# A change to a kernel

A Trainium2 kernel in raw Bass. Each change is traced through the code before it is run; then its result is given, and at the end why.

## The inputs

From the reference program:

~~~python
D_MODEL = 1024
BATCH = 1
SEQ = 256
DEPTH = 2
HEAD_DIM = 64
FOX_HEADS = 4
SB_HEADS = 4
MLA_HEADS = 4
MLA_Q_RANK = 256
MLA_KV_RANK = 128
MLA_NOPE_DIM = 64
MLA_ROPE_DIM = 32
MLA_V_DIM = 128
ROPE_THETA = 10000.0
BLOCK_Q = 128
FOX_W = FOX_HEADS * HEAD_DIM
SB_W = SB_HEADS * HEAD_DIM
MLA_W = MLA_HEADS * MLA_V_DIM
MIX_W = FOX_W + SB_W + MLA_W
IN_SPLITS = (FOX_W, FOX_W, FOX_W, FOX_HEADS, SB_W, SB_W, SB_W, MLA_Q_RANK, MLA_KV_RANK, MLA_ROPE_DIM)
IN_W = sum(IN_SPLITS)
PEER_HEADS = 8
PEER_NKEYS = 128
PEER_EXPERTS = PEER_NKEYS * PEER_NKEYS
PEER_QDIM = 128
PEER_TOPK = 16
TOKEN_CHUNK = 128
PLE_DIM = 256
EPS = 1e-6
kernel_name = "hymba_fox_stickbreak_mla_peer_trunk"
_drawn_inputs = setup_inputs
def setup_inputs(seed: int = 0) -> dict:
    key = jax.random.key(seed)
    ks = jax.random.split(key, 24)
    f32 = jnp.float32
    def normal(k, shape, scale):
        return jax.random.normal(k, shape, f32) * scale
    def gain(k, shape):
        return 1.0 + 0.02 * jax.random.normal(k, shape, f32)
    return {
        "x": normal(ks[0], (BATCH, SEQ, D_MODEL), 1.0),
        "p": normal(ks[1], (DEPTH, BATCH, SEQ, PLE_DIM), 1.0),
        "positions": jnp.broadcast_to(jnp.arange(SEQ, dtype=jnp.int32), (BATCH, SEQ)),
        "norm_mix_g": gain(ks[2], (DEPTH, D_MODEL)),
        "w_in": normal(ks[3], (DEPTH, D_MODEL, IN_W), D_MODEL ** -0.5),
        "b_forget": jax.random.uniform(ks[4], (DEPTH, FOX_HEADS), f32, 1.0, 5.0),
        "mla_q_norm_g": gain(ks[5], (DEPTH, MLA_Q_RANK)),
        "w_uq": normal(ks[6], (DEPTH, MLA_Q_RANK, MLA_HEADS * (MLA_NOPE_DIM + MLA_ROPE_DIM)), MLA_Q_RANK ** -0.5),
        "mla_kv_norm_g": gain(ks[7], (DEPTH, MLA_KV_RANK)),
        "w_ukv": normal(ks[8], (DEPTH, MLA_KV_RANK, MLA_HEADS * (MLA_NOPE_DIM + MLA_V_DIM)), MLA_KV_RANK ** -0.5),
        "mix_out_norm_g": gain(ks[9], (DEPTH, MIX_W)),
        "w_o": normal(ks[10], (DEPTH, MIX_W, D_MODEL), MIX_W ** -0.5),
        "norm_ffn_g": gain(ks[11], (DEPTH, D_MODEL)),
        "peer_w_query": normal(ks[12], (DEPTH, D_MODEL, PEER_HEADS * PEER_QDIM), D_MODEL ** -0.5),
        "peer_sub_keys": normal(ks[13], (DEPTH, PEER_HEADS, 2, PEER_NKEYS, PEER_QDIM // 2), (PEER_QDIM // 2) ** -0.5),
        "peer_u": normal(ks[14], (DEPTH, PEER_EXPERTS, D_MODEL), D_MODEL ** -0.5),
        "peer_v": normal(ks[15], (DEPTH, PEER_EXPERTS, D_MODEL), PEER_HEADS ** -0.5),
        "w_ple": normal(ks[16], (DEPTH, PLE_DIM, D_MODEL), PLE_DIM ** -0.5),
        "ple_norm_g": gain(ks[17], (DEPTH, D_MODEL)),
        "w_ple_gate": normal(ks[18], (DEPTH, D_MODEL, D_MODEL), D_MODEL ** -0.5),
        "final_norm_g": gain(ks[19], (D_MODEL,)),
    }
def setup_inputs(seed=0):
    import zlib
    import numpy as np
    out = dict(_drawn_inputs(seed))
    spreads = {}
    factors = {'mla_q_norm_g': 2.987, 'ple_norm_g': 24.427, 'final_norm_g': 8.086}
    for name, (base, spread) in spreads.items():
        noise = np.random.default_rng([zlib.crc32(name.encode()), seed]).standard_normal(out[name].shape)
        drawn = base * np.exp(spread * noise) if base else spread * noise
        out[name] = __import__('jax').numpy.asarray(drawn.astype(out[name].dtype))
    for name, factor in factors.items():
        out[name] = (out[name] * factor).astype(out[name].dtype)
    return out
~~~

## The kernel

This version passes the check below. Parts that the changes do not touch are left out, as marked.

~~~python
from contextlib import ExitStack
import numpy as np
import concourse.bass as bass
from concourse import mybir
ALU = mybir.AluOpType
ACT = mybir.ActivationFunctionType
AX_X = mybir.AxisListType.X
F32 = mybir.dt.float32
I32 = mybir.dt.int32
U32 = mybir.dt.uint32
P = 128
D = 1024
KT = D // P
SEQ, TILES, DEPTH = 256, 2, 2
STEPS = DEPTH * TILES
HEADS, HD = 4, 64
NOPE, ROPE, VD = 64, 32, 128
QK = NOPE + ROPE
QR, KVR = 256, 128
FOX_SCALE, MLA_SCALE = HD ** -0.5, QK ** -0.5
IN_W = 3 * 256 + 4 + 3 * 256 + QR + KVR + ROPE
EPS = 1e-6
PH, NKEY, TOPK = 8, 128, 16
EXPERTS = NKEY * NKEY
PAIRS = PH * TOPK
RING, GROUP = 8, 4
GROUPS = PAIRS // GROUP
WRING, WSLOT = 4, 2048
NEG = -1e30
HALF = ROPE // 2
C_ID, C_LE, C_GT, C_ONE, C_CAUSAL, C_STRICT, C_SEL, C_FREQ, C_IOTA = 0, 128, 256, 384, 512, 640, 768, 1280, 1296
C_W = 1312
G_MIX, G_Q, G_KV, G_OUT, G_PLE, G_W = 0, 8, 10, 11, 19, 27
IN_LOADS = [("in", k) for k in range(KT)]
REST_LOADS = [("latent", 0)] + [("out", k) for k in range(KT // 2)] + \
             [("query", k) for k in range(KT // 2)] + [("keys", 0)]
EMBED_LOADS = [("ple", 0)] + [("gate", k) for k in range(KT // 2)]
CHUNKS, CHUNK_HEADS = 4, PH // 4
CHUNK_PAIRS = CHUNK_HEADS * TOPK
def layer_tile(s):
    return s // TILES, s % TILES
# ... lines 42 to 49 left out
class Shares:
    def __init__(self, stream, step, turns):
        self.stream, self.step, self.turns, self.n = stream, step, turns, 0
    def __call__(self):
        a = self.n * GROUPS // self.turns
        self.n += 1
        b = self.n * GROUPS // self.turns
        assert self.n <= self.turns
        self.stream(self.step, a, b)
FRONT_TURNS, LEAVE_TURNS, REST_TURNS, CHOOSE_TURNS, EMBED_TURNS = 5, 1, 13, 2 * CHUNKS, 3
def window_turns(w):
    n = 1 + (EMBED_TURNS if w >= 1 else 0)
    if w == 0:
        n += CHOOSE_TURNS - 2
    if w + 1 < STEPS:
        n += (FRONT_TURNS + LEAVE_TURNS if w >= 1 else 0) + REST_TURNS + CHOOSE_TURNS
    return n
def share_out(stream, step, a, b):
    if a % 2 and a < b:
        stream.group(step, a // 2, 1)
        a += 1
    if b - a >= 4:
        stream.loop(step, a // 2, b // 2)
        a = b // 2 * 2
    while a < b:
        stream.group(step, a // 2, a % 2)
        a += 1
class Stream:
    def __init__(self, eng, body):
        self.eng, self.body = eng, body
    def group(self, step, i, half):
        self.body(step, i, half)
    def loop(self, step, lo, hi):
        with self.eng.Fori(lo, hi) as i:
            for half in range(2):
                self.body(step, i, half)
    def __call__(self, step, a, b):
        share_out(self, step, a, b)
def walk(stream, parts):
    def nothing():
        pass
    ahead = parts["ahead"]
    parts["front"](0, ahead)
    parts["leave"](0, ahead)
    parts["rest"](0, ahead)
    parts["choose"](0, 0, ahead)
    parts["leave"](1, nothing)
    for w in range(STEPS):
        parts["begin"](w)
        turn = Shares(stream, w, window_turns(w))
        if w == 0:
            for c in range(1, CHUNKS):
                parts["choose"](0, c, turn)
        if w >= 1:
            parts["embed"](w - 1, turn)
        if w + 1 < STEPS:
            if w >= 1:
                parts["front"](w + 1, turn)
                parts["leave"](w + 1, turn)
            parts["rest"](w + 1, turn)
            for c in range(CHUNKS):
                parts["choose"](w + 1, c, turn)
        else:
            parts["finish"](0)
        assert turn.n == turn.turns - 1
        turn()
    parts["begin"](STEPS)
    parts["embed"](STEPS - 1, nothing)
    parts["finish"](1)
def trunk(nc, x, p_t, pos, gains, forget_b, ffn_g, final_g, w_in, w_latent, w_out, w_query, keys,
          rows, w_ple, w_gate, consts, out):
    with ExitStack() as ctx:
        def sb(name, shape, dt=F32):
            return ctx.enter_context(nc.sbuf_tensor(name, shape, dt))
        def sem(name):
            return ctx.enter_context(nc.semaphore(name))
# ... lines 126 to 136 left out
        fb = sb("fb", [P, DEPTH, HEADS])
# ... lines 138 to 140 left out
        posi = sb("posi", [P, TILES], I32)
# ... lines 142 to 157 left out
        F8 = sb("F8", [P, HEADS])
        FT = sb("FT", [P, SEQ])
# ... lines 160 to 179 left out
        gsum = sb("gsum", [P, 2, PH])
        gate = sb("gate", [P, 2, PAIRS])
        ids = sb("ids", [P, 2, PAIRS], I32)
        pre = sb("pre", [P, RING])
        gel = sb("gel", [P, RING])
        act_w = sb("act_w", [P, RING])
        diag = sb("diag", [P, RING, P])
        acc = ctx.enter_context(nc.psum_tensor("acc", [P, 2, 512], F32))
        bank = [ctx.enter_context(nc.psum_tensor(f"bank{i}", [P, 512], F32)) for i in range(6)]
        ident = cst[:, C_ID:C_ID + P]
# ... lines 190 to 209 left out
        small_in = sem("small_in")
# ... lines 211 to 214 left out
        dotted = sem("dotted")
        gelued = sem("gelued")
        weighted = sem("weighted")
        diag_ready = sem("diag_ready")
# ... lines 219 to 221 left out
        gate_ready = sem("gate_ready")
        dve_done = sem("dve_done")
        act_done = sem("act_done")
# ... lines 225 to 232 left out
        cum_copied = sem("cum_copied")
# ... lines 234 to 242 left out
        cum_ready = sem("cum_ready")
# ... lines 244 to 269 left out
        def leave_banks(s):
            return (bank[2], bank[3]) if s == 1 else (bank[0], bank[1])
        order = weight_order()
        block = ctx.enter_context(nc.Block())
        def wait_products(eng, kind, s, last=KT):
            eng.wait_ge(weight_used, 1 + max(n for n, (a, k, b) in enumerate(order) if (a, b) == (kind, s) and k <= last))
        def front_banks(s):
            return [acc[:, 0, :], acc[:, 1, :], acc[:, 0, :], acc[:, 1, :]] if s == 1 else [b[:, :] for b in bank[2:6]]
        def waiter(eng):
            seen = {}
            def next_of(s, n=1):
                seen[s.name] = seen.get(s.name, 0) + n
                eng.wait_ge(s, seen[s.name])
            return next_of
        @block.sync
        def _(sp):
            def load(dst, src, s):
                sp.dma_start(dst, src).then_inc(s, 16)
            load(h[:, 0, :], x[0:P, :], x_in[0])
            load(cst[:], consts, consts_in)
            load(gn[:], gains, consts_in)
            for k in range(KT):
                load(ring[:, k, 0:IN_W], w_in[0, k * P:(k + 1) * P, :], slab_in[k])
                if k == 3:
                    load(h[:, 1, :], x[P:2 * P, :], x_in[1])
            load(fb[:], forget_b.partition_broadcast(P), small_in)
            load(posi[:], pos, small_in)
            source = {
                "in": lambda l, k: w_in[l, k * P:(k + 1) * P, :],
                "latent": lambda l, k: w_latent[l],
                "out": lambda l, k: w_out[l, 2 * k * P:2 * (k + 1) * P, :].rearrange("(a p) n -> p a n", p=P),
                "query": lambda l, k: w_query[l, 2 * k * P:2 * (k + 1) * P, :].rearrange("(a p) n -> p a n", p=P),
                "gate": lambda l, k: w_gate[l, 2 * k * P:2 * (k + 1) * P, :].rearrange("(a p) n -> p a n", p=P),
                "ple": lambda l, k: w_ple[l].rearrange("(a p) n -> p a n", p=P),
                "keys": lambda l, k: keys[l],
            }
            for n, (kind, k, s) in enumerate(order):
                if n >= WRING:
                    sp.wait_ge(weight_used, n - WRING + 1)
                src = source[kind](layer_tile(s)[0], k)
                if len(src.shape) == 3:
                    dst = wring[:, n % WRING, :].rearrange("p (a n) -> p a n", a=2)
                else:
                    dst = wring[:, n % WRING, 0:src.shape[1]]
                sp.dma_start(dst, src).then_inc(weight_in[n % WRING], 16)
                if n == WRING - 1:
                    load(gffn[:], ffn_g.partition_broadcast(P), late_in)
                    load(gfin[:], final_g.partition_broadcast(P), late_in)
                    load(pT[:], p_t.rearrange("(a p) s -> p a s", p=P), late_in)
            for t in range(TILES):
                sp.wait_ge(result_ready, t + 1)
                sp.dma_start(out[t * P:(t + 1) * P, :], (y, rows_n)[t][:, :]).then_inc(stored, 16)
            sp.wait_ge(stored, 16 * TILES)
        @block.gpsimd
        def _(pool):
            for n in range(STEPS * PAIRS):
                w, k = divmod(n, PAIRS)
                if k % CHUNK_PAIRS == 0:
                    pool.wait_ge(ids_ready, n // CHUNK_PAIRS + 1)
                if n < RING:
                    pool.wait_ge(slab_used, n + 1)
                else:
                    pool.wait_ge(row_used, n - RING + 1)
                pool.indirect_dma_start(
                    out=ring[:, n % RING, :], out_offset=None, in_=rows,
                    in_offset=bass.IndirectOffsetOnAxis(ap=ids[:, w % 2, k:k + 1], axis=0),
                ).then_inc(row_in[n % RING], 16)
        @block.tensor
        def _(pe):
            next_of = waiter(pe)
            used = [0]
            def weights(ahead_by=0):
                n = used[0] + ahead_by
                pe.wait_ge(weight_in[n % WRING], 16 * (n // WRING + 1))
                return wring[:, n % WRING, :]
            def release(last):
                used[0] += 1
                last.then_inc(weight_used, 1)
            def experts(step, i, half):
                for j in range(half * GROUP, half * GROUP + GROUP):
                    pe.wait_ge(diag_ready, step * PAIRS + i * RING + j + 1)
                    for c in range(2):
                        last = pe.matmul(acc[:, c, :], diag[:, j, :], ring[:, j, D + c * 512:D + c * 512 + 512],
                                         start=False, stop=True, skip_group_check=True)
                    last.then_inc(row_used, 1)
# ... lines 355 to 364 left out
            def turn_rows(src):
                for k in range(KT):
                    last = pe.transpose(bank[k // 4][:, k % 4 * P:k % 4 * P + P], src[:, k * P:(k + 1) * P], ident)
                last.then_inc(turned, 1)
            def project(s, part, k, w, hT_s):
                b = front_banks(s)
                a, z = k == 0, k == KT - 1
                if part == 0:
                    for i in range(2):
                        for col in range(4):
                            c0 = 772 * i + col * P
                            last = pe.matmul(b[i][:, col * P:(col + 1) * P], w[:, c0:c0 + P], hT_s[:, k, :],
                                             start=(a and col == 0), stop=z, skip_group_check=True)
                else:
                    pe.matmul(b[2][:, 0:260], hT_s[:, k, :], w[:, 512:772], start=a, stop=z, skip_group_check=True)
                    pe.matmul(b[2][:, 260:420], hT_s[:, k, :], w[:, 1796:1956], start=False, stop=z, skip_group_check=True)
                    last = pe.matmul(b[3][:, :], hT_s[:, k, :], w[:, 1284:1796], start=a, stop=z, skip_group_check=True)
                return last
# ... lines 383 to 409 left out
            def front(s, turn):
# ... lines 411 to 416 left out
                for k in range(KT):
# ... lines 418 to 425 left out
                        release(last)
                    elif k == KT - 1:
                        last.then_inc(projected, 1)
                    if k % 2 and k < KT - 1:
                        turn()
                turn()
            ahead_turn = [0]
            def ahead():
                n = ahead_turn[0]
                ahead_turn[0] += 1
                if n == 2:
                    next_of(normed)
                    turn_rows(rows_n)
                first = {5: (0, 2), 6: (2, 3), 7: (3, 5), 8: (5, 6), 9: (6, 7), 10: (7, 8)}.get(n, (0, 0))
                second = {12: (0, 2), 13: (2, 3), 16: (3, 5), 18: (5, 6), 19: (6, 8)}.get(n, (0, 0))
                if n == 5:
                    next_of(hT_ready, 2)
                for k in range(*first):
                    last = project(1, 0, k, ring[:, k, :], hT_next)
                    if k == KT - 1:
                        last.then_inc(ahead_heads, 1)
                if n == 12:
                    next_of(heads_ready, 6)
                for k in range(*second):
                    project(1, 1, k, ring[:, k, :], hT_next).then_inc(slab_used, 1)
            def leave(s, turn):
                l, t = layer_tile(s)
                cum, turned_lat = leave_banks(s)
                next_of(normed)
                for k in range(3):
                    last = pe.transpose(turned_lat[:, k * P:(k + 1) * P], lat[:, k * P:(k + 1) * P], ident)
                last.then_inc(latent_turned, 1)
                turn()
                next_of(logf_ready)
                pe.matmul(cum[:, 0:HEADS], tri_le, logf[:, t, :], start=True, stop=(t == 0))
                if t:
                    pe.matmul(cum[:, 0:HEADS], ones, logf[:, 0, :], start=False, stop=True)
                last = pe.matmul(cum[0:HEADS, P:2 * P], logf[:, t, :], tri_le, start=True, stop=(t == 0))
                if t:
                    last = pe.matmul(cum[0:HEADS, P:2 * P], logf[:, 0, :], ones, start=False, stop=True)
                last.then_inc(cum_ready, 1)
            def rest(s, turn):
                l, t = layer_tile(s)
                next_of(latT_ready)
                next_of(cum_copied)
# ... lines 471 to 518 left out
                for k in range(KT // 2):
# ... lines 520 to 524 left out
                                             w[:, a * D + c * 512:a * D + c * 512 + 512],
                                             start=(first and a == 0), stop=(stop and a == 1), skip_group_check=True)
                    release(last)
                    if k == 1:
                        turn()
                turn()
                next_of(normed)
                turn_rows(xc[:, s % 2, :])
                turn()
                next_of(hT_ready, 2)
                for k in range(KT // 2):
# ... lines 536 to 540 left out
                                             start=(k == 0 and a == 0 and hd % 4 == 0),
                                             stop=(k == KT // 2 - 1 and a == 1), skip_group_check=True)
                    release(last)
                    if k == 1:
                        turn()
                turn()
                next_of(query_ready, 2)
                w = weights()
                for hp in range(2 * PH):
# ... lines 550 to 552 left out
                release(last)
            def choose(s, c, turn):
                turn()
                turn()
            def embed(s, turn):
                l, t = layer_tile(s)
                if s == 0:
                    pe.wait_ge(late_in, 48)
                w = weights()
                for c in range(2):
                    for k in range(2):
                        last = pe.matmul(bank[4 + c][:, :], pT[:, 2 * l + k, t * P:(t + 1) * P],
                                         w[:, k * D + c * 512:k * D + c * 512 + 512], start=(k == 0), stop=(k == 1))
                release(last)
                pe.wait_ge(acc_read, 2 * (s + 1))
                turn_rows(h[:, t, :])
                turn()
                next_of(hT_ready, 2)
                for c in range(2):
                    for k in range(KT // 2):
                        w = weights(k if c == 0 else 0)
                        for a in range(2):
                            last = pe.matmul(bank[2 + c][:, :], hT[:, 2 * k + a, :],
                                             w[:, a * D + c * 512:a * D + c * 512 + 512],
                                             start=(k == 0 and a == 0), stop=(k == KT // 2 - 1 and a == 1))
                        if c == 1:
                            release(last)
                        elif k == KT // 2 - 1:
                            last.then_inc(gate_half, 1)
                    turn()
            walk(Stream(pe, experts), {"front": front, "leave": leave, "rest": rest, "choose": choose, "embed": embed,
                                       "begin": begin, "finish": lambda t: None, "ahead": ahead})
        @block.scalar
        def _(act):
            next_of = waiter(act)
            def experts(step, i, half):
                j0 = half * GROUP
                cols = bass.ds(i * RING + j0, GROUP)
                act.wait_ge(dotted, step * PAIRS + i * RING + j0 + GROUP)
                act.activation(gel[:, j0:j0 + GROUP], pre[:, j0:j0 + GROUP], ACT.Gelu).then_inc(gelued, 1)
                act.wait_ge(gelued, step * GROUPS + 2 * i + half + 1)
                for j in range(j0, j0 + GROUP):
                    last = act.activation(act_w[:, j:j + 1], gate[:, step % 2, bass.ds(i * RING + j, 1)], ACT.Copy,
                                          scale=gel[:, j:j + 1])
                last.then_inc(weighted, 1)
                act.wait_ge(weighted, step * GROUPS + 2 * i + half + 1)
                for j in range(j0, j0 + GROUP):
                    act.activation(diag[:, j, :], ident, ACT.Copy, scale=act_w[:, j:j + 1]).then_inc(diag_ready, 1)
            def stream(step, a, b):
                if b > a:
                    act.wait_ge(gate_ready, step * CHUNKS + -(-b * GROUP // CHUNK_PAIRS))
                experts_stream(step, a, b)
            experts_stream = Stream(act, experts)
            def exps(s, src, slot, scale):
                l, t = layer_tile(s)
                next_of(peak_ready)
                for hd in range(HEADS):
                    act.activation(src[:, hd, 0:(t + 1) * P], src[:, hd, 0:(t + 1) * P], ACT.Exp,
                                   bias=peak[:, slot, hd:hd + 1], scale=scale,
                                   accum_out=den[:, slot, hd:hd + 1]).then_inc(probs_ready, 1)
            def copy_probsT(s):
                l, t = layer_tile(s)
                next_of(probs_turned)
                for kt in range(t + 1):
                    act.activation(probsT[:, kt, :], bank[2 + kt][:, :], ACT.Copy).then_inc(probsT_ready, 1)
            def copy_heads(s):
                l, t = layer_tile(s)
                here = slice(t * P, (t + 1) * P)
                for b, qT, kT in zip(front_banks(s), (qTf, qTs), (kTf, kTs)):
                    q2 = b[:, 0:256].rearrange("p (g c) -> p g c", g=2)
                    pairs = qT[:].rearrange("p (g two) c -> p g two c", two=2)
                    for half in range(2):
                        r = slice(half * HD, (half + 1) * HD)
                        act.activation(pairs[r, :, half, :], q2[r, :, :], ACT.Copy).then_inc(heads_ready, 1)
                    act.activation(kT[:, :, here], b[:, 256:512].rearrange("p (g c) -> p g c", g=2),
                                   ACT.Copy).then_inc(heads_ready, 1)
            ahead_turn = [0]
            def ahead():
                n = ahead_turn[0]
                ahead_turn[0] += 1
                if n == 1:
                    act.wait_ge(angles_ready, 2)
                    act.activation(sin[:], ang[:], ACT.Sin).then_inc(trig_ready, 1)
                    act.activation(cos[:], turns_n[:], ACT.Sin).then_inc(trig_ready, 1)
                if n == 11:
                    next_of(ahead_heads)
                    copy_heads(1)
            def front(s, turn):
                for _ in range(FRONT_TURNS):
                    turn()
            def leave(s, turn):
# ... lines 644 to 647 left out
                elif s == 1:
                    act.wait_ge(slab_used, KT)
                else:
                    wait_products(act, "in", s)
                if s != 1:
                    copy_heads(s)
                next_of(forget_in)
                act.activation(zf[:, 2, :], zf[:, 1, :], ACT.Exp, scale=-1.0).then_inc(act_done, 1)
                next_of(act_done)
                act.activation(zf[:, 2, :], zf[:, 2, :], ACT.Ln, bias=1.0).then_inc(forget_ln, 1)
                next_of(latents_left)
                for dst, b in zip((vf, vs), front_banks(s)[2:]):
                    act.activation(dst[:, t, :], b[:, 0:256], ACT.Copy).then_inc(heads_ready, 1)
                turn()
            def rest(s, turn):
                l, t = layer_tile(s)
                here = slice(t * P, (t + 1) * P)
                turn()
                wait_products(act, "latent", s)
                next_of(latent_r)
                r = inv[:, 1, 1:2]
                for c in range(2):
                    kv = bank[3 + c][:, 0:384].rearrange("p (h c) -> p h c", h=2)
                    act.activation(kf[:, 2 * c:2 * c + 2, 0:NOPE], kv[:, :, 0:NOPE], ACT.Copy, scale=r).then_inc(latent_copied, 1)
                    act.activation(vm[:, t, 2 * c:2 * c + 2, :], kv[:, :, NOPE:NOPE + VD], ACT.Copy,
                                   scale=r).then_inc(latent_copied, 1)
                turn()
                exps(s, fox_s, 0, FOX_SCALE)
                next_of(full_turned)
                act.activation(qTm[0:QK, :, :], bank[4][0:QK, :].rearrange("p (h c) -> p h c", h=HEADS),
                               ACT.Copy).then_inc(full_ready, 1)
                act.activation(kTm[0:QK, :, here], bank[5][0:QK, :].rearrange("p (h c) -> p h c", h=HEADS),
                               ACT.Copy).then_inc(full_ready, 1)
                turn()
                copy_probsT(s)
                next_of(stick_scored)
                for kt in range(t + 1):
                    act.activation(soft[:, kt, :], bank[kt][:, :], ACT.Abs, scale=FOX_SCALE).then_inc(act_done, 1)
                next_of(act_done, t + 1)
                for kt in range(t + 1):
                    act.activation(soft[:, kt, :], soft[:, kt, :], ACT.Exp, scale=-1.0).then_inc(act_done, 1)
                next_of(act_done, t + 1)
                for kt in range(t + 1):
                    act.activation(soft[:, kt, :], soft[:, kt, :], ACT.Ln, bias=1.0).then_inc(soft_ready, 1)
                turn()
                next_of(stick_sum)
                for kt in range(t + 1):
                    act.activation(soft[:, kt, :], logb[:, kt, :], ACT.Exp).then_inc(stick_exp, 1)
                turn()
                exps(s, mla_s, 1, MLA_SCALE)
                turn()
                copy_probsT(s)
                turn()
                turn()
                turn()
                turn()
                turn()
                turn()
                turn()
                wait_products(act, "query", s)
                for c in range(2):
                    act.activation(queryT[:, 4 * c:4 * c + 4, :], bank[2 + c][:, :].rearrange("p (h c) -> p h c", h=4),
                                   ACT.Copy).then_inc(query_ready, 1)
            def choose(s, c, turn):
                turn()
                next_of(gate_in)
                part = best_v[:, c * CHUNK_HEADS:(c + 1) * CHUNK_HEADS, :]
                act.activation(part, part, ACT.Exp, scale=ffn_r[:, s % 2:s % 2 + 1]).then_inc(gate_exp, 1)
                turn()
            def embed(s, turn):
                turn()
                turn()
                turn()
                next_of(ple_r)
                for c in range(2):
                    if c == 0:
                        next_of(gate_half)
                    else:
                        wait_products(act, "gate", s)
                    act.activation(gate_s[:, c * 512:(c + 1) * 512], bank[2 + c][:, :], ACT.Sigmoid,
                                   scale=inv[:, 1, 0:1]).then_inc(sig_ready, 1)
            walk(stream, {"front": front, "leave": leave, "rest": rest, "choose": choose, "embed": embed,
                          "begin": lambda w: None, "finish": lambda t: None, "ahead": ahead})
        @block.vector
        def _(dve):
            next_of = waiter(dve)
            def link(ins):
                ins.then_inc(dve_done, 1)
                next_of(dve_done)
            def experts(step, i, half):
                for j in range(half * GROUP, half * GROUP + GROUP):
                    dve.wait_ge(row_in[j], (step * (PAIRS // RING) + i + 1) * 16)
                    u = ring[:, j, 0:D]
                    dve.tensor_tensor_reduce(out=u, in0=u, in1=xc[:, step % 2, :], scale=1.0, scalar=0.0,
                                             op0=ALU.mult, op1=ALU.add, accum_out=pre[:, j:j + 1]).then_inc(dotted, 1)
            def rsqrt(sizes, done=dve_done):
                n = len(sizes)
                v, g, a, b = (inv[:, i, 0:n] for i in range(4))
                for i, size in enumerate(sizes):
                    link(dve.tensor_scalar(inv[:, 0, i:i + 1], ssq[:, i:i + 1], 1.0 / size, EPS, ALU.mult, ALU.add))
                link(dve.tensor_scalar(g.bitcast(U32), v.bitcast(U32), 1, None, ALU.logical_shift_right))
                link(dve.tensor_scalar(g.bitcast(I32), g.bitcast(I32), -1.0, float(0x5f3759df), ALU.mult, ALU.add))
                for i in range(3):
                    link(dve.tensor_tensor(a, g, v, ALU.mult))
                    link(dve.scalar_tensor_tensor(out=b, in0=a, scalar=-0.5, in1=g, op0=ALU.mult, op1=ALU.mult))
                    last = dve.scalar_tensor_tensor(out=g, in0=b, scalar=1.5, in1=g, op0=ALU.add, op1=ALU.mult)
                    s = done if i == 2 else dve_done
                    last.then_inc(s, 1)
                    next_of(s)
            def squares(src, i, junk):
                link(dve.tensor_tensor_reduce(out=junk, in0=src, in1=src, scale=1.0, scalar=0.0,
                                              op0=ALU.mult, op1=ALU.add, accum_out=ssq[:, i:i + 1]))
            def norm_rows(src):
                squares(src, 0, rows_n[:, :])
                rsqrt([D])
                dve.tensor_scalar(rows_n[:, :], src, inv[:, 1, 0:1], None, ALU.mult).then_inc(normed, 1)
            def copy_hT(gain, hT=hT):
                next_of(turned)
                for c in range(2):
                    src = bank[c][:, :].rearrange("p (k c) -> p k c", k=4)
                    if gain is None:
                        ins = dve.tensor_copy(hT[:, 4 * c:4 * c + 4, :], src)
                    else:
                        g = gain[:, 4 * c:4 * c + 4].unsqueeze(2).broadcast_to([P, 4, P])
                        ins = dve.tensor_tensor(hT[:, 4 * c:4 * c + 4, :], src, g, ALU.mult)
                    ins.then_inc(hT_ready, 1)
# ... lines 774 to 831 left out
            def ahead():
                n = ahead_turn[0]
                ahead_turn[0] += 1
                if n == 1:
                    dve.wait_ge(small_in, 32)
                    angles()
                    dve.wait_ge(x_in[1], 16)
                    norm_rows(h[:, 1, :])
                if n == 3:
                    copy_hT(gn[:, 0, G_MIX:G_MIX + KT], hT_next)
            def leave(s, turn):
                l, t = layer_tile(s)
                if s == 0:
                    dve.wait_ge(projected, 1)
                elif s == 1:
                    dve.wait_ge(slab_used, KT)
                else:
                    wait_products(dve, "in", s)
# ... lines 850 to 862 left out
                dve.tensor_tensor(latT[:], leave_banks(s)[1][:, 0:384].rearrange("p (k c) -> p k c", k=3),
                                  gn[:, l, G_Q:G_Q + 3].unsqueeze(2).broadcast_to([P, 3, P]),
                                  ALU.mult).then_inc(latT_ready, 1)
                squares(lat[:, 0:QR], 0, rows_n[:, 0:QR])
                squares(lat[:, QR:], 1, rows_n[:, QR:QR + KVR])
                rsqrt([QR, KVR], latent_r)
                turn()
            def rest(s, turn):
                l, t = layer_tile(s)
                here = slice(t * P, (t + 1) * P)
                next_of(cum_ready)
                cum = leave_banks(s)[0]
                link(dve.tensor_scalar(F8[:], cum[:, 0:HEADS], 1.0 / FOX_SCALE, None, ALU.mult))
                dve.tensor_copy(FT[0:HEADS, here], cum[0:HEADS, P:2 * P]).then_inc(cum_copied, 1)
                turn()
                wait_products(dve, "latent", s)
                q3 = bank[2][:, 0:384].rearrange("p (h c) -> p h c", h=HEADS)
# ... lines 880 to 932 left out
                for i, (a, b) in enumerate(bounds):
                    squares(y[:, a:b], i, rows_n[:, a:b])
                rsqrt([b - a for a, b in bounds])
                turn()
                turn()
                for i, (b0, slab) in enumerate(((2, 0), (4, 1), (0, 3))):
                    wait_products(dve, "out", s, slab)
                    for c in range(2):
# ... lines 941 to 950 left out
                rsqrt([D])
                link(dve.tensor_copy(ffn_r[:, s % 2:s % 2 + 1], inv[:, 1, 0:1]))
                link(dve.tensor_scalar(xs, xs, inv[:, 1, 0:1], None, ALU.mult))
                turn()
                turn()
            def top16(lists, values, indices, data, spare):
                for i in lists:
                    ins = dve.max(out=values[:, i, 0:8], in_=data(i))
# ... lines 959 to 1020 left out
            def begin(w):
                if w == 0:
                    return
                dve.wait_ge(row_used, w * PAIRS)
                for c in range(2):
                    dve.tensor_copy(h[:, (w - 1) % 2, c * 512:(c + 1) * 512], acc[:, c, :]).then_inc(acc_read, 1)
                dve.wait_ge(acc_read, 2 * w)
            def embed(s, turn):
                l, t = layer_tile(s)
                turn()
                copy_hT(gn[:, l, G_PLE:G_PLE + KT])
                squares(h[:, t, :], 0, rows_n[:, :])
                rsqrt([D], ple_r)
                turn()
                turn()
                for c in range(2):
                    next_of(sig_ready)
                    g = gate_s[:, c * 512:(c + 1) * 512]
                    part = h[:, t, c * 512:(c + 1) * 512]
                    link(dve.tensor_tensor(g, g, bank[4 + c][:, :], ALU.mult))
                    link(dve.tensor_tensor(part, part, g, ALU.add))
# ... lines 1042 to 1044 left out
                rsqrt([D])
                dve.scalar_tensor_tensor(out=dst[:, :], in0=h[:, t, :], scalar=inv[:, 1, 0:1], in1=gfin[:],
                                         op0=ALU.mult, op1=ALU.mult).then_inc(result_ready, 1)
            walk(Stream(dve, experts), {"front": front, "leave": leave, "rest": rest, "choose": choose, "embed": embed,
                                        "begin": begin, "finish": finish, "ahead": ahead})
def constants():
    c = np.zeros((P, C_W), np.float32)
    i = np.arange(P)
    c[:, C_ID:C_ID + P] = np.eye(P)
    c[:, C_LE:C_LE + P] = i[:, None] <= i[None, :]
    c[:, C_GT:C_GT + P] = i[:, None] > i[None, :]
    c[:, C_ONE:C_ONE + P] = 1.0
    c[:, C_CAUSAL:C_CAUSAL + P] = np.where(i[None, :] <= i[:, None], 0.0, NEG)
    c[:, C_STRICT:C_STRICT + P] = i[:, None] < i[None, :]
    for hd in range(HEADS):
        c[hd, C_SEL + hd * P:C_SEL + (hd + 1) * P] = -1.0 / FOX_SCALE
    c[:, C_FREQ:C_FREQ + HALF] = np.float32(10000.0) ** (-np.arange(HALF, dtype=np.float32) / np.float32(HALF))
    c[:, C_IOTA:C_IOTA + TOPK] = np.arange(TOPK)
    return c
def kernel(x, p, positions, norm_mix_g, w_in, b_forget, mla_q_norm_g, w_uq, mla_kv_norm_g, w_ukv,
# ... lines 1065 to 1094 left out
    for name, a in arrays.items():
        a = np.ascontiguousarray(a)
        feed["in_" + name] = a
        aps[name] = nc.dram_tensor("in_" + name, a.shape, mybir.dt.from_np(a.dtype), kind="ExternalInput").ap()
    out = nc.dram_tensor("out", (SEQ, D), F32, kind="ExternalOutput").ap()
# ... lines 1100 to 1103 left out
~~~

## The check

Each version is built for the chip and then run in the instruction-level simulator with its race detector on. The run must end, and the outputs must be finite and agree with the reference within bounds. A version can fail by a data race, a semaphore race, a deadlock, NaN or inf, wrong values, a read of memory that it has not written, or a refusal by the build. The simulator fills memory that was never written with NaN and refuses most reads of bytes that still belong to an earlier tile.

## Change 1, to the kernel above

~~~diff
--- before.py
+++ after.py
@@ -55,8 +55,12 @@
         self.n += 1
         b = self.n * GROUPS // self.turns
         assert self.n <= self.turns
-        self.stream(self.step, a, b)
-FRONT_TURNS, LEAVE_TURNS, REST_TURNS, CHOOSE_TURNS, EMBED_TURNS = 5, 1, 13, 2 * CHUNKS, 3
+        if self.n == self.turns and self.step == STEPS - 1:
+            self.stream(self.step, a, b - 1)
+            self.stream.last(self.step, b - 1)
+        else:
+            self.stream(self.step, a, b)
+FRONT_TURNS, LEAVE_TURNS, REST_TURNS, CHOOSE_TURNS, EMBED_TURNS = KT + 1, 1, 17, 2 * CHUNKS, 5
 def window_turns(w):
     n = 1 + (EMBED_TURNS if w >= 1 else 0)
     if w == 0:
@@ -83,6 +87,8 @@
         with self.eng.Fori(lo, hi) as i:
             for half in range(2):
                 self.body(step, i, half)
+    def last(self, step, g):
+        self.body(step, g // 2, g % 2, 1)
     def __call__(self, step, a, b):
         share_out(self, step, a, b)
 def walk(stream, parts):
@@ -101,6 +107,7 @@
             for c in range(1, CHUNKS):
                 parts["choose"](0, c, turn)
         if w >= 1:
+            parts["lift"](w - 1)
             parts["embed"](w - 1, turn)
         if w + 1 < STEPS:
             if w >= 1:
@@ -111,6 +118,7 @@
                 parts["choose"](w + 1, c, turn)
         else:
             parts["finish"](0)
+            parts["lift"](w)
         assert turn.n == turn.turns - 1
         turn()
     parts["begin"](STEPS)
@@ -180,6 +188,7 @@
         gsum = sb("gsum", [P, 2, PH])
         gate = sb("gate", [P, 2, PAIRS])
         ids = sb("ids", [P, 2, PAIRS], I32)
+        table_spare = sb("table_spare", [P, 1])
         pre = sb("pre", [P, RING])
         gel = sb("gel", [P, RING])
         act_w = sb("act_w", [P, RING])
@@ -288,12 +297,12 @@
             load(h[:, 0, :], x[0:P, :], x_in[0])
             load(cst[:], consts, consts_in)
             load(gn[:], gains, consts_in)
+            load(fb[:], forget_b.partition_broadcast(P), small_in)
+            load(posi[:], pos, small_in)
             for k in range(KT):
                 load(ring[:, k, 0:IN_W], w_in[0, k * P:(k + 1) * P, :], slab_in[k])
-                if k == 3:
+                if k == 1:
                     load(h[:, 1, :], x[P:2 * P, :], x_in[1])
-            load(fb[:], forget_b.partition_broadcast(P), small_in)
-            load(posi[:], pos, small_in)
             source = {
                 "in": lambda l, k: w_in[l, k * P:(k + 1) * P, :],
                 "latent": lambda l, k: w_latent[l],
@@ -345,7 +354,7 @@
             def release(last):
                 used[0] += 1
                 last.then_inc(weight_used, 1)
-            def experts(step, i, half):
+            def experts(step, i, half, unit=GROUP):
                 for j in range(half * GROUP, half * GROUP + GROUP):
                     pe.wait_ge(diag_ready, step * PAIRS + i * RING + j + 1)
                     for c in range(2):
@@ -426,25 +435,23 @@
                         release(last)
                     elif k == KT - 1:
                         last.then_inc(projected, 1)
-                    if k % 2 and k < KT - 1:
-                        turn()
-                turn()
+                    turn()
             ahead_turn = [0]
             def ahead():
                 n = ahead_turn[0]
                 ahead_turn[0] += 1
-                if n == 2:
+                if n == 3:
                     next_of(normed)
                     turn_rows(rows_n)
-                first = {5: (0, 2), 6: (2, 3), 7: (3, 5), 8: (5, 6), 9: (6, 7), 10: (7, 8)}.get(n, (0, 0))
-                second = {12: (0, 2), 13: (2, 3), 16: (3, 5), 18: (5, 6), 19: (6, 8)}.get(n, (0, 0))
-                if n == 5:
+                first = {9: (0, 2), 10: (2, 3), 11: (3, 5), 12: (5, 6), 13: (6, 7), 14: (7, 8)}.get(n, (0, 0))
+                second = {27: (0, 8)}.get(n, (0, 0))
+                if n == 9:
                     next_of(hT_ready, 2)
                 for k in range(*first):
                     last = project(1, 0, k, ring[:, k, :], hT_next)
                     if k == KT - 1:
                         last.then_inc(ahead_heads, 1)
-                if n == 12:
+                if n == 27:
                     next_of(heads_ready, 6)
                 for k in range(*second):
                     project(1, 1, k, ring[:, k, :], hT_next).then_inc(slab_used, 1)
@@ -525,9 +532,7 @@
                                              w[:, a * D + c * 512:a * D + c * 512 + 512],
                                              start=(first and a == 0), stop=(stop and a == 1), skip_group_check=True)
                     release(last)
-                    if k == 1:
-                        turn()
-                turn()
+                    turn()
                 next_of(normed)
                 turn_rows(xc[:, s % 2, :])
                 turn()
@@ -541,9 +546,7 @@
                                              start=(k == 0 and a == 0 and hd % 4 == 0),
                                              stop=(k == KT // 2 - 1 and a == 1), skip_group_check=True)
                     release(last)
-                    if k == 1:
-                        turn()
-                turn()
+                    turn()
                 next_of(query_ready, 2)
                 w = weights()
                 for hp in range(2 * PH):
@@ -554,7 +557,7 @@
             def choose(s, c, turn):
                 turn()
                 turn()
-            def embed(s, turn):
+            def lift(s):
                 l, t = layer_tile(s)
                 if s == 0:
                     pe.wait_ge(late_in, 48)
@@ -564,6 +567,8 @@
                         last = pe.matmul(bank[4 + c][:, :], pT[:, 2 * l + k, t * P:(t + 1) * P],
                                          w[:, k * D + c * 512:k * D + c * 512 + 512], start=(k == 0), stop=(k == 1))
                 release(last)
+            def embed(s, turn):
+                l, t = layer_tile(s)
                 pe.wait_ge(acc_read, 2 * (s + 1))
                 turn_rows(h[:, t, :])
                 turn()
@@ -579,30 +584,31 @@
                             release(last)
                         elif k == KT // 2 - 1:
                             last.then_inc(gate_half, 1)
-                    turn()
-            walk(Stream(pe, experts), {"front": front, "leave": leave, "rest": rest, "choose": choose, "embed": embed,
+                        if k % 2:
+                            turn()
+            walk(Stream(pe, experts), {"front": front, "leave": leave, "rest": rest, "choose": choose, "embed": embed, "lift": lift,
                                        "begin": begin, "finish": lambda t: None, "ahead": ahead})
         @block.scalar
         def _(act):
             next_of = waiter(act)
-            def experts(step, i, half):
-                j0 = half * GROUP
-                cols = bass.ds(i * RING + j0, GROUP)
-                act.wait_ge(dotted, step * PAIRS + i * RING + j0 + GROUP)
-                act.activation(gel[:, j0:j0 + GROUP], pre[:, j0:j0 + GROUP], ACT.Gelu).then_inc(gelued, 1)
-                act.wait_ge(gelued, step * GROUPS + 2 * i + half + 1)
-                for j in range(j0, j0 + GROUP):
-                    last = act.activation(act_w[:, j:j + 1], gate[:, step % 2, bass.ds(i * RING + j, 1)], ACT.Copy,
-                                          scale=gel[:, j:j + 1])
-                last.then_inc(weighted, 1)
-                act.wait_ge(weighted, step * GROUPS + 2 * i + half + 1)
-                for j in range(j0, j0 + GROUP):
-                    act.activation(diag[:, j, :], ident, ACT.Copy, scale=act_w[:, j:j + 1]).then_inc(diag_ready, 1)
-            def stream(step, a, b):
-                if b > a:
-                    act.wait_ge(gate_ready, step * CHUNKS + -(-b * GROUP // CHUNK_PAIRS))
-                experts_stream(step, a, b)
-            experts_stream = Stream(act, experts)
+            def experts(step, i, half, unit=GROUP):
+                for n, j0 in enumerate(range(half * GROUP, (half + 1) * GROUP, unit)):
+                    group = step * GROUPS + 2 * i + half + n + 1
+                    act.wait_ge(dotted, step * PAIRS + i * RING + j0 + unit)
+                    act.activation(gel[:, j0:j0 + unit], pre[:, j0:j0 + unit], ACT.Gelu).then_inc(gelued, 1)
+                    act.wait_ge(gelued, group)
+                    for j in range(j0, j0 + unit):
+                        last = act.activation(act_w[:, j:j + 1], gate[:, step % 2, bass.ds(i * RING + j, 1)], ACT.Copy,
+                                              scale=gel[:, j:j + 1])
+                    last.then_inc(weighted, 1)
+                    act.wait_ge(weighted, group)
+                    for j in range(j0, j0 + unit):
+                        act.activation(diag[:, j, :], ident, ACT.Copy, scale=act_w[:, j:j + 1]).then_inc(diag_ready, 1)
+            class GatedStream(Stream):
+                def __call__(self, step, a, b):
+                    if b > a:
+                        act.wait_ge(gate_ready, step * CHUNKS + -(-b * GROUP // CHUNK_PAIRS))
+                    share_out(self, step, a, b)
             def exps(s, src, slot, scale):
                 l, t = layer_tile(s)
                 next_of(peak_ready)
@@ -634,7 +640,7 @@
                     act.wait_ge(angles_ready, 2)
                     act.activation(sin[:], ang[:], ACT.Sin).then_inc(trig_ready, 1)
                     act.activation(cos[:], turns_n[:], ACT.Sin).then_inc(trig_ready, 1)
-                if n == 11:
+                if n == 16:
                     next_of(ahead_heads)
                     copy_heads(1)
             def front(s, turn):
@@ -649,12 +655,12 @@
                     act.wait_ge(slab_used, KT)
                 else:
                     wait_products(act, "in", s)
-                if s != 1:
-                    copy_heads(s)
                 next_of(forget_in)
                 act.activation(zf[:, 2, :], zf[:, 1, :], ACT.Exp, scale=-1.0).then_inc(act_done, 1)
                 next_of(act_done)
                 act.activation(zf[:, 2, :], zf[:, 2, :], ACT.Ln, bias=1.0).then_inc(forget_ln, 1)
+                if s != 1:
+                    copy_heads(s)
                 next_of(latents_left)
                 for dst, b in zip((vf, vs), front_banks(s)[2:]):
                     act.activation(dst[:, t, :], b[:, 0:256], ACT.Copy).then_inc(heads_ready, 1)
@@ -697,13 +703,8 @@
                 exps(s, mla_s, 1, MLA_SCALE)
                 turn()
                 copy_probsT(s)
-                turn()
-                turn()
-                turn()
-                turn()
-                turn()
-                turn()
-                turn()
+                for _ in range(REST_TURNS - 6):
+                    turn()
                 wait_products(act, "query", s)
                 for c in range(2):
                     act.activation(queryT[:, 4 * c:4 * c + 4, :], bank[2 + c][:, :].rearrange("p (h c) -> p h c", h=4),
@@ -715,9 +716,10 @@
                 act.activation(part, part, ACT.Exp, scale=ffn_r[:, s % 2:s % 2 + 1]).then_inc(gate_exp, 1)
                 turn()
             def embed(s, turn):
-                turn()
-                turn()
-                turn()
+                for _ in range(EMBED_TURNS):
+                    turn()
+                act.activation(table_spare[:], ident[:, 0:1], ACT.Sigmoid).then_inc(act_done, 1)
+                next_of(act_done)
                 next_of(ple_r)
                 for c in range(2):
                     if c == 0:
@@ -726,7 +728,7 @@
                         wait_products(act, "gate", s)
                     act.activation(gate_s[:, c * 512:(c + 1) * 512], bank[2 + c][:, :], ACT.Sigmoid,
                                    scale=inv[:, 1, 0:1]).then_inc(sig_ready, 1)
-            walk(stream, {"front": front, "leave": leave, "rest": rest, "choose": choose, "embed": embed,
+            walk(GatedStream(act, experts), {"front": front, "leave": leave, "rest": rest, "choose": choose, "embed": embed, "lift": lambda s: None,
                           "begin": lambda w: None, "finish": lambda t: None, "ahead": ahead})
         @block.vector
         def _(dve):
@@ -734,7 +736,7 @@
             def link(ins):
                 ins.then_inc(dve_done, 1)
                 next_of(dve_done)
-            def experts(step, i, half):
+            def experts(step, i, half, unit=GROUP):
                 for j in range(half * GROUP, half * GROUP + GROUP):
                     dve.wait_ge(row_in[j], (step * (PAIRS // RING) + i + 1) * 16)
                     u = ring[:, j, 0:D]
@@ -837,7 +839,7 @@
                     angles()
                     dve.wait_ge(x_in[1], 16)
                     norm_rows(h[:, 1, :])
-                if n == 3:
+                if n == 4:
                     copy_hT(gn[:, 0, G_MIX:G_MIX + KT], hT_next)
             def leave(s, turn):
                 l, t = layer_tile(s)
@@ -863,6 +865,10 @@
                 dve.tensor_tensor(latT[:], leave_banks(s)[1][:, 0:384].rearrange("p (k c) -> p k c", k=3),
                                   gn[:, l, G_Q:G_Q + 3].unsqueeze(2).broadcast_to([P, 3, P]),
                                   ALU.mult).then_inc(latT_ready, 1)
+                next_of(cum_ready)
+                cum = leave_banks(s)[0]
+                link(dve.tensor_scalar(F8[:], cum[:, 0:HEADS], 1.0 / FOX_SCALE, None, ALU.mult))
+                dve.tensor_copy(FT[0:HEADS, t * P:(t + 1) * P], cum[0:HEADS, P:2 * P]).then_inc(cum_copied, 1)
                 squares(lat[:, 0:QR], 0, rows_n[:, 0:QR])
                 squares(lat[:, QR:], 1, rows_n[:, QR:QR + KVR])
                 rsqrt([QR, KVR], latent_r)
@@ -870,10 +876,6 @@
             def rest(s, turn):
                 l, t = layer_tile(s)
                 here = slice(t * P, (t + 1) * P)
-                next_of(cum_ready)
-                cum = leave_banks(s)[0]
-                link(dve.tensor_scalar(F8[:], cum[:, 0:HEADS], 1.0 / FOX_SCALE, None, ALU.mult))
-                dve.tensor_copy(FT[0:HEADS, here], cum[0:HEADS, P:2 * P]).then_inc(cum_copied, 1)
                 turn()
                 wait_products(dve, "latent", s)
                 q3 = bank[2][:, 0:384].rearrange("p (h c) -> p h c", h=HEADS)
@@ -933,8 +935,8 @@
                 for i, (a, b) in enumerate(bounds):
                     squares(y[:, a:b], i, rows_n[:, a:b])
                 rsqrt([b - a for a, b in bounds])
-                turn()
-                turn()
+                for _ in range(KT // 2):
+                    turn()
                 for i, (b0, slab) in enumerate(((2, 0), (4, 1), (0, 3))):
                     wait_products(dve, "out", s, slab)
                     for c in range(2):
@@ -951,8 +953,8 @@
                 rsqrt([D])
                 link(dve.tensor_copy(ffn_r[:, s % 2:s % 2 + 1], inv[:, 1, 0:1]))
                 link(dve.tensor_scalar(xs, xs, inv[:, 1, 0:1], None, ALU.mult))
-                turn()
-                turn()
+                for _ in range(KT // 2):
+                    turn()
             def top16(lists, values, indices, data, spare):
                 for i in lists:
                     ins = dve.max(out=values[:, i, 0:8], in_=data(i))
@@ -1031,8 +1033,8 @@
                 copy_hT(gn[:, l, G_PLE:G_PLE + KT])
                 squares(h[:, t, :], 0, rows_n[:, :])
                 rsqrt([D], ple_r)
-                turn()
-                turn()
+                for _ in range(EMBED_TURNS - 1):
+                    turn()
                 for c in range(2):
                     next_of(sig_ready)
                     g = gate_s[:, c * 512:(c + 1) * 512]
@@ -1045,7 +1047,7 @@
                 rsqrt([D])
                 dve.scalar_tensor_tensor(out=dst[:, :], in0=h[:, t, :], scalar=inv[:, 1, 0:1], in1=gfin[:],
                                          op0=ALU.mult, op1=ALU.mult).then_inc(result_ready, 1)
-            walk(Stream(dve, experts), {"front": front, "leave": leave, "rest": rest, "choose": choose, "embed": embed,
+            walk(Stream(dve, experts), {"front": front, "leave": leave, "rest": rest, "choose": choose, "embed": embed, "lift": lambda s: None,
                                         "begin": begin, "finish": finish, "ahead": ahead})
 def constants():
     c = np.zeros((P, C_W), np.float32)
~~~

### Trace

1. The diff, hunk by hunk:
 - `Shares`: the final turn of window 3 is split into `stream(a, b-1)` and `stream.last`. Turn constants become FRONT 9, REST 17, EMBED 5; LEAVE stays 1.
 - `Stream.last` calls the body with `unit=1`.
 - `walk` gains `lift(w-1)` before `embed`, and `lift(w)` after `finish(0)`.
 - `table_spare` is a new [128,1] SBUF buffer.
 - Sync engine: the `fb` and `posi` loads move earlier, and `x_in[1]` loads after slab 1.
 - Tensor: turns in `front`, `rest` and `embed`; new `ahead` numbers; `embed` split into `lift` (banks 4 and 5) and the rest.
 - Scalar: `experts` by unit, `GatedStream`, `copy_heads(1)` at n=16, `copy_heads(s)` moved after the Ln, more turns, a Sigmoid into `table_spare`.
 - Vector: `copy_hT` at n=4; the `cum_ready` wait, `F8`, `FT` and `cum_copied` moved from `rest` into `leave`; more turns.

2. Do the turn counts agree?
 - Tensor `front`: the old total of 5 was 3 in the loop, 1 at the end and so 1 in the unseen head; now it is 1+8=9.
 - Tensor `rest`: 8 unseen, then 4+1+4, giving 17. Scalar `rest`: 6+11=17. Vector `rest`: 2+2 became 4+4, which adds 4, so 17.
 - `embed`: tensor 1+2·2=5, scalar 5, vector 1+4=5.
 - Vector `front` is left out and is not guessed at.
 - The printed counts match.

3. Does the split last group count correctly?
 - Window 3 has `1 + EMBED_TURNS` = 6 turns. The last has a = 5·32//6 = 26 and b = 32.
 - `share_out(26,31)` runs loop(13,15), then group (15,0). `last(3,31)` gives i=15, half=1.
 - On scalar, `group` = 96+30+1+n+1 = 128+n for n=0..3. 127 increments of `gelued` precede it, so the waits match.
 - The `dotted` wait is 384+120+j0+1 for j0=4..7, which the vector engine supplies one row at a time.
 - The gate wait for b=31 is 12+4=16, the full count.
 - Tensor and vector accept `unit` and ignore it. This closes.

4. Does the `ahead` numbering hold?
 - Now `front` is n=0..8, `leave` is 9, `rest` is 10..26, and `choose` is 27 and 28.
 - Tensor n=3 waits `normed`, which the vector engine raises at n=1; vector n=4 waits `turned`; tensor n=9 waits `hT_ready`.
 - `ahead_heads` comes at tensor n=14, and scalar consumes it at n=16, after its MLA `copy_probsT`.
 - `heads_ready` counts 6+2 for step 0 and 6 for tile 1. The tensor wait of six at n=27 follows in that order, and no wait points backwards among these.
 - The `small_in` loads only move earlier. Its wait of 32 still covers both.

5. Scalar `leave` now takes `forget_in` before `copy_heads(s)`. Could the vector engine need `heads_ready` before raising `forget_in`? The raising lines are left out, so this carries no weight. `table_spare` is written by one Sigmoid of `ident`, a constant column already loaded, and is never read. It is a legal SBUF operand.

6. The moved `cum_ready` wait. The vector `leave` now runs:
 - `latT` … `.then_inc(latT_ready, 1)`
 - `next_of(cum_ready)`
 - `F8`, `FT`, `cum_copied`, the squares, `rsqrt`
 - `turn()`

 The old wait stood in `rest`, after that `turn()`. The tensor `leave` is unchanged and fully printed: transposes, `last.then_inc(latent_turned, 1)`, `turn()`, `next_of(logf_ready)`, the cum matmuls, and finally `last.then_inc(cum_ready, 1)`. So on the tensor side the turn precedes `cum_ready`, while on the vector side `cum_ready` precedes the turn. Does the tensor turn need the vector turn?

7. Calls of `leave`, in order:
 - `leave(0, ahead)`: the tensor turn is n=9, which waits `hT_ready` from vector n=4, already passed, and runs two projections. No cycle.
 - `leave(1, nothing)`: the turn is empty. No cycle.
 - `leave(2, turn)` in window 1: the turn is a real share of experts.

8. Window 1 by hand.
 - `window_turns(1)` = 1+5+9+1+17+8 = 41. `embed` takes turns 0..4, `front` 5..13, and `leave` turn 14.
 - That turn has a = 14·32//41 = 448//41 = 10 and b = 480//41 = 11, so exactly one group, number 10 (i=5, half=0).
 - Tensor: `pe.wait_ge(diag_ready, step * PAIRS + i * RING + j + 1)` = 128+40+0+1 = 169.
 - Scalar raises `diag_ready` past 168 only after `dotted` reaches 128+40+4 = 172.
 - `dotted` has one producer, the vector `experts`. After turn 13 that engine has done groups 0..9, so `dotted` = 128+40 = 168.

9. The cycle:
 - vector is held at `next_of(cum_ready)`, before its turn 14;
 - `cum_ready` is raised by tensor only after its turn 14;
 - tensor turn 14 waits `diag_ready` ≥ 169;
 - scalar waits `dotted` ≥ 172, which vector turn 14 would supply.

 Could an unseen vector line supply group 10 earlier? Part of the vector `leave` is left out, but one `turn()` is printed at its end and `LEAVE_TURNS` is 1. The assertion `turn.n == turn.turns - 1` fixes the total. No other printed producer of `cum_ready` or `dotted` exists. Each engine's waits hold its own later instructions, so nothing can slip past. The cycle is closed.

10. The remaining place, `lift`. In window 3, `lift(3)` writes banks 4 and 5 with `start=True` after `embed(2)`. The vector `embed(2)` reads `bank[4 + c]` after `sig_ready`, which follows the gate products. The tensor stream has no printed wait on those reads before `lift(3)`: its last `embed` turn waits only on expert rows, which the vector engine does before the reads. The Trainium skill's PSUM page says two engines on one bank and quadrant are not arbitrated, so this is a possible race. It sits two windows after the cycle.

11. Can something fail before window 1's `leave(2)`? Window 0 uses `rest(1)` and `choose`; in `rest` the cum work is merely gone, and `cum_copied` is raised earlier in `leave(1)`. `embed(0)` and `front(2)` have matching turns. `lift(0)` keeps its old place in the tensor order.

12. Weighing: the stop in window 1 is certain on every schedule and comes before the possible bank race of window 3. The run should hang, with tensor, scalar and vector waiting on one another.

Verdict before the run: it deadlocks (chance of passing: 3 in 100).

### Result

The version deadlocked.

~~~text
DeadlockException: Deadlock detected!
simulate(): machine quiescent with 61 timeline(s) still parked — deadlock:
  core 0 I-140: parked on SemWait { wait: SyncWait { sync_type: semaphore, id: 109, ant_name: Some("weight_used"), wait_mode: sem_ge_imm, wait_value: Some(34), wait_reg: None }, receive_overhead_ns: 0 }
  core 0 I-3580: parked on SemWait { wait: SyncWait { sync_type: semaphore, id: 121, ant_name: Some("diag_ready"), wait_mode: sem_ge_imm, wait_value: Some(169), wait_reg: None }, receive_overhead_ns: 29 }
[cut]
~~~

## Trying a fix

Steps 8 and 9: I-3580, parked on `diag_ready` 169, is the tensor wait they computed; `weight_used` 34 on I-140 is another wait; 59 timelines are cut. Tensor must raise `cum_ready` before its turn. Step 10's bank race needs `result_ready` before `lift(3)`.

~~~diff
--- before.py
+++ after.py
@@ -463,5 +463,4 @@
                     last = pe.transpose(turned_lat[:, k * P:(k + 1) * P], lat[:, k * P:(k + 1) * P], ident)
                 last.then_inc(latent_turned, 1)
-                turn()
                 next_of(logf_ready)
                 pe.matmul(cum[:, 0:HEADS], tri_le, logf[:, t, :], start=True, stop=(t == 0))
@@ -472,4 +471,5 @@
                     last = pe.matmul(cum[0:HEADS, P:2 * P], logf[:, 0, :], ones, start=False, stop=True)
                 last.then_inc(cum_ready, 1)
+                turn()
             def rest(s, turn):
                 l, t = layer_tile(s)
@@ -560,4 +560,6 @@
             def lift(s):
                 l, t = layer_tile(s)
+                if s == STEPS - 1:
+                    pe.wait_ge(result_ready, 1)
                 if s == 0:
                     pe.wait_ge(late_in, 48)
~~~

Vector now gets `cum_ready` without group 10, so its turn 14 can supply `dotted`. `leave(1, nothing)` already ran in this order. Turn counts are unchanged. In window 3 `finish(0)` raises `result_ready` after vector's linked reads of banks 4 and 5 and takes no turn, so the new wait should close no cycle. Left-out lines and later windows may still hide a race, but the printed order favours a pass. Chance of passing: 85 in 100.

The patched version passed the check.

The run confirms that the patch ends the deadlock, a cure that keeps `cum_ready` in the vector `leave`; it was not run on a chip. Tensor now takes its share after the cum products instead of between them and the transposes. "Tensor must raise" is too strong: taking the vector turn before `next_of(cum_ready)` would also do. "Needs `result_ready`" is too: waiting for the bank reads would suffice.

## Why change 1 failed

The rule comes from the code: each engine runs its own stream in order, so a wait before a turn on one engine must not be fed from behind the same turn on another engine whose share of that turn waits for the first engine's share.

Before the change both engines took that turn first, and the vector engine asked for the cum products only in `rest`. A chip would hang too (not run): the same waits stand in the program.

The trace in hindsight. The verdict before the run was right. Steps 6 to 9 decided it and hold. Step 5, the matching turns of `front(2)` in step 11 and the unseen part of the vector `leave` in step 9 rested on left-out lines; the parked tensor wait settles the last. Step 10's possible race in window 3 was not reached by the failing run, and the patched version carries a wait against it from the start. Whether its lack would have raised an error is not run.

To carry over. When a wait is moved ahead of a point where several engines each take a share of common work, check that its increment is issued before the same point on the producing engine, or that the producer's share there does not wait for the waiting engine's share. Take a trip where that share is not empty.
